# A change to a kernel

A Trainium2 kernel in raw Bass. Each change is traced through the code before it is run; then its result is given, and at the end why.

## The inputs

From the reference program:

~~~python
D_MODEL = 1024
BATCH = 1
SEQ = 256
DEPTH = 2
CHUNK = 64
EPS = 1e-6
F_MIN = 1e-6
DKA = 128
HA = D_MODEL // DKA
WA = HA * DKA
HB = 8
DKB = D_MODEL // HB
DVB = 2 * DKB
WB_QK = HB * DKB
WB_V = HB * DVB
ROPE_BASE = 10000.0
RET_GN_EPS = 1e-5
NC = 64
HC = D_MODEL // NC
WC = HC * NC
W_LORA = 64
A_LORA = 64
RWKV_GN_EPS = 64e-5
C_SHIFT = 3 * WC + 2 * W_LORA + 2 * A_LORA
IN_SIZES = (WA, WA, WA, WA, WA,
            WB_QK, WB_QK, WB_V, WB_V,
            C_SHIFT, WC,
            3 * D_MODEL)
IN_OFFSETS = tuple(int(v) for v in np.cumsum(IN_SIZES)[:-1])
N_IN = int(sum(IN_SIZES))
_first_inputs = first_inputs
_narrow_inputs = first_inputs
N_A_LAYERS = DEPTH // 2
N_B_LAYERS = DEPTH - N_A_LAYERS
D_FF = 2816
FFN_HALF = 0.5
MEM_TOKENS = 256
MEM_HEADS = 4
MEM_HEAD_DIM = 64
MEM_WIDTH = MEM_HEADS * MEM_HEAD_DIM
MIX_WIDTH = D_MODEL - MEM_WIDTH
CONV_CH = MIX_WIDTH
CONV_WIDTH = 3
MLA_HEADS = 6
QK_NOPE_DIM = 128
QK_ROPE_DIM = 64
V_HEAD_DIM = 128
Q_BLOCK = 128
def setup_inputs(seed=0):
    out = dict(first_inputs(seed))
    for name, value in second_inputs(seed + 1).items():
        if name != "x":
            out[name + "_2"] = value
    return out
def setup_inputs(seed=0):
    import zlib
    import numpy as np
    out = dict(_drawn_inputs(seed))
    spreads = {}
    factors = {'norm_g_2': 4.346,
     'mem_norm_g_2': 34.793,
     'g_mem_q_2': 42.979,
     'g_mem_k_2': 36.833,
     'g_q_lora_2': 36.054,
     'g_q_nope_2': 39.042,
     'g_q_rope_2': 63.225,
     'kv_norm_g_2': 36.483,
     'g_ckv_2': 45.263,
     'g_k_nope_2': 44.891,
     'g_k_rope_2': 57.421}
    for name, (base, spread) in spreads.items():
        noise = np.random.default_rng([zlib.crc32(name.encode()), seed]).standard_normal(out[name].shape)
        drawn = base * np.exp(spread * noise) if base else spread * noise
        out[name] = __import__('jax').numpy.asarray(drawn.astype(out[name].dtype))
    for name, factor in factors.items():
        out[name] = (out[name] * factor).astype(out[name].dtype)
    return out
~~~

## The kernel

This version passes the check below. Parts that the changes do not touch are left out, as marked.

~~~python
import math
from contextlib import ExitStack
import numpy as np
import concourse.bass as bass
from concourse import mybir
F32 = mybir.dt.float32
U32 = mybir.dt.uint32
I32 = mybir.dt.int32
ALU = mybir.AluOpType
ACT = mybir.ActivationFunctionType
AX = mybir.AxisListType
P = 128
D = 1024
T = 256
TT = T // P
KT = D // P
DEPTH = 2
HB = 8
DKA = 128
DVB = 256
HC, NC = 16, 64
C_SHIFT = 3 * D + 256
D_FF = 2816
FT = D_FF // P
MIX = 768
MLA_H = 6
QR = 64
QLORA = 384
KVLORA = 256
MEM_H, MEM_D = 4, 64
EPS = 1e-6
F_MIN = 1e-6
RET_EPS = 1e-5
RWKV_EPS = 64e-5
DECAY = math.exp(-0.5)
LEVELS = (64, 32, 16, 8, 4, 2, 1)
SLOT = 2048
SLOTS = 5
RWKV_PART, HGRN_PART, RET_PART = 11850, 5860, 5640
IN_SIZES = (D,) * 5 + (D, D, 2 * D, 2 * D) + (C_SHIFT, D, 3 * D)
IN_OFF = dict(zip(("a_q", "a_ff", "a_fb", "a_i", "a_g", "b_q", "b_k", "b_v", "b_g", "c_s", "c_g", "merge"),
# ... lines 42 to 46 left out
    for qt in range(4):
# ... lines 48 to 58 left out
    def add(name, n):
        nonlocal at
        cols[name] = at
        at += n
# ... lines 63 to 75 left out
VC, NV = vector_columns()
CF_NAMES = (("eye", P), ("rot", P), ("block_ones", P), ("ones", P), ("dist", TT * T), ("cos", T), ("sin", T),
            ("scan", T), ("causal", P), ("inv_freq", 32))
CF = {}
# ... lines 80 to 83 left out
NCF = _at
CM_NAMES = tuple((f"lvl{h}", P) for h in LEVELS) + (("dir0", T), ("dir1", T), ("first0", P), ("first1", P))
CM = {}
# ... lines 87 to 90 left out
NCM = _at
def constants():
# ... lines 93 to 95 left out
    def put(name, a):
        f[:, CF[name][0]:CF[name][0] + CF[name][1]] = a
    def mask(name, a):
        m[:, CM[name][0]:CM[name][0] + CM[name][1]] = a
    put("eye", p == c)
# ... lines 101 to 105 left out
    half = DKA // 2
# ... lines 107 to 120 left out
    def __init__(self, queue):
        self.queue, self.signals, self.value, self.end = queue, False, 0, 0.0
SIGNAL = {(a, b): {"pe": 260.0, "dve": 200.0, "act": 200.0}.get(a, 200.0)
          for a in ("pe", "dve", "act", "pool", "sp") for b in ("pe", "dve", "act", "pool", "sp")}
SIGNAL["dve", "dve"] = SIGNAL["dve", "act"] = SIGNAL["act", "dve"] = SIGNAL["act", "act"] = 130.0
TABLE = {ACT.Exp: 0, ACT.Tanh: 2, ACT.Sigmoid: 2, ACT.Sqrt: 3, ACT.Ln: 5, ACT.Silu: 18, ACT.Sin: 9}
TABLE_NS = 1283.0
class Queue:
    def __init__(self, name, sem):
        self.name, self.sem, self.items, self.last, self.fence = name, sem, [], None, []
        self.mine = None
        self.clock = 0.0
    def do(self, fn, *after, chain=False, cost=60.0):
        waits = [w for a in after for w in (a if isinstance(a, (list, tuple)) and not _is_dma(a) else [a])
                 if w is not None] + self.fence
        self.fence = []
        if chain and self.last is not None:
            waits.append(self.last)
        step = Step(self)
        self.items.append((fn, waits, step))
        self.last = self.mine = step
        step.end = self.clock = max([self.clock] + [w.end + SIGNAL[self.name, w.queue.name] for w in waits
                                                    if isinstance(w, Step)]) + cost
        return step
    def dma(self, fn, sem_value, *after):
        def start(e):
            fn(e).then_inc(sem_value[0], 16)
        self.do(start, *after)
        return sem_value
    def count(self):
        for _, waits, _ in self.items:
            for w in waits:
                if isinstance(w, Step):
                    w.signals = True
    def number(self):
        n = 0
        for _, _, step in self.items:
            n += step.signals
            step.value = n
    def emit(self, e):
        seen = {}
        for fn, waits, step in self.items:
            need = {}
            for w in waits:
# ... lines 165 to 173 left out
NO_WAIT = True
class Part:
    def __init__(self, base, size, old):
        self.base, self.size, self.old, self.at = base, size, old, base
def _is_dma(a):
    return isinstance(a, tuple) and len(a) == 2 and isinstance(a[1], int)
class Program:
    def __init__(self, nc, ctx, t):
        self.nc, self.ctx, self.t = nc, ctx, t
        def sb(name, n, dt=F32):
            return ctx.enter_context(nc.sbuf_tensor(name, [P, n], dt))
        def sem(name):
            return ctx.enter_context(nc.semaphore(name))
# ... lines 187 to 202 left out
        self.arena_t = sb("arena", self.arena_size)
        self.banks = [ctx.enter_context(nc.psum_tensor(f"bank{i}", [P, 512], F32)) for i in range(8)]
# ... lines 205 to 210 left out
    def arena(self, part=None):
        if part is None:
            part = Part(0, self.arena_size, [q.last for q in (self.pe, self.dve, self.act, self.pool)])
        self.part = part
        part.at = part.base
        old = [w for w in part.old if w is not None]
        for q in (self.dve, self.act, self.pool):
            q.fence += old
        self.scratch_free = old
# ... lines 220 to 248 left out
    def take(self, *shape):
        n = int(np.prod(shape))
        p = self.part
        assert p.at + n <= p.base + p.size, (p.at, n, p.base, p.size)
        a = self.arena_t[:, p.at:p.at + n]
        p.at += n
        return _view(a, shape)
    def bank(self):
        i, readers = self.bank_list.pop(0)
        return i, self.banks[i][:, :], readers
    def release(self, i, *steps):
        self.bank_list.append((i, list(steps)))
    def const(self, name):
        o, n = CF[name]
        return self.cf[:, o:o + n]
    def mask(self, name):
        o, n = CM[name]
        return self.cm[:, o:o + n]
    def col(self, name, i=0):
        o = VC[name] + i
        return self.vec[:, o:o + 1]
    def load(self, dst, src, *after):
        s = self.sem(f"load{self.n_misc}")
        self.n_misc += 1
        return self.sp.dma(lambda e: e.dma_start(dst, src), (s, 16), *after)
    def weights(self, tensor, offset, kt, n):
        i, reader = self.slot_list.pop(0)
        self.slot_uses[i] += 1
        w = kt * n
        dst = self.ring[:, i * SLOT:i * SLOT + w]
        src = tensor[offset:offset + P * w].rearrange("(p f) -> p f", p=P)
        loaded = self.sp.dma(lambda e: e.dma_start(dst, src), (self.slot_sem[i], 16 * self.slot_uses[i]),
                             reader)
        return i, dst.rearrange("p (k n) -> p k n", k=kt), loaded
    def slot_done(self, i):
        self.slot_list.append((i, self.pe.last))
    def mm(self, out, lhsT, rhs, start, stop, *after):
        return self.pe.do(lambda e: e.matmul(out, lhsT, rhs, start=start, stop=stop, skip_group_check=True), *after,
                          cost=_free(out) / 0.6)
    def transpose(self, out, in_, *after):
        eye = self.const("eye")
        return self.pe.do(lambda e: e.transpose(out, in_, eye), *after, cost=_free(out) / 0.6)
    def tt(self, q, out, a, b, op, *after):
        return q.do(lambda e: e.tensor_tensor(out, a, b, op), *after, chain=True, cost=_dve(out))
    def ts(self, q, out, a, s1, op0, s2=None, op1=None, after=()):
        if op1 is None:
            return q.do(lambda e: e.tensor_scalar(out, a, s1, None, op0), *after, chain=True,
                        cost=_dve(out))
        return q.do(lambda e: e.tensor_scalar(out, a, s1, s2, op0, op1), *after, chain=True,
                    cost=_dve(out))
    def stt(self, out, a, s, b, op0, op1, *after):
        return self.dve.do(lambda e: e.scalar_tensor_tensor(out, a, s, b, op0, op1), *after, chain=True,
                           cost=_dve(out))
    def pcopy(self, out, mask, data, *after):
        return self.dve.do(lambda e: e.copy_predicated(out, mask, data), *after, chain=True, cost=_dve(out))
    def reduce(self, out, in_, op, *after):
        return self.dve.do(lambda e: e.tensor_reduce(out, in_, AX.X, op), *after, chain=True, cost=_dve(in_))
    def activation(self, out, in_, func, *after, bias=None, scale=1.0, accum=None):
        kw = {}
        if bias is not None:
            kw["bias"] = bias
        if accum is not None:
            kw["accum_out"] = accum
        load = func in TABLE and TABLE[func] != self.table and not (func == ACT.Tanh and self.table == 0)
        if load:
            self.table = TABLE[func]
        return self.act.do(lambda e: e.activation(out, in_, func, scale=scale, **kw), *after, chain=True,
                           cost=_act(out) + (TABLE_NS if load else 0.0))
    def silu(self, out, bank, last):
        s = self.activation(out, bank, ACT.Sigmoid, last)
        return self.tt(self.dve, out, out, bank, ALU.mult, s)
    def copy(self, q, out, in_, *after):
        if q is self.act:
            return q.do(lambda e: e.copy(out, in_), *after, chain=True, cost=_act(out))
        return q.do(lambda e: e.tensor_copy(out, in_), *after, chain=True, cost=_dve(out))
    def memset(self, q, out, v, *after):
        return q.do(lambda e: e.memset(out, v), *after, chain=True)
    def rstd(self, out, in_, scale, eps, *after):
        s = self.ts(self.dve, out, in_, scale, ALU.mult, eps, ALU.add, after=after)
        r = self.activation(out, out, ACT.Sqrt, s)
        return self.dve.do(lambda e: e.reciprocal(out, out), r, chain=True, cost=6 * _dve(out))
def _free(a):
    n = 1
    for s in a.shape[1:]:
        n *= s
    return n
def _dve(a):
    return (_free(a) + 66) / 0.96
def _act(a):
    return (_free(a) + 75) / 1.2
def _view(a, shape):
    if len(shape) == 1:
        return a
    names = "abcdef"[:len(shape)]
    return a.rearrange(f"p ({' '.join(names)}) -> p {' '.join(names)}",
                       **{n: s for n, s in zip(names, shape)})
def norm_features(g, src, gain, out, out_read, after=()):
    sq = g.take(TT, D)
    ss = g.take(TT)
# ... lines 348 to 354 left out
    for k0 in range(0, KT, 2):
        b, bank, free = g.bank()
# ... lines 357 to 370 left out
def transpose_features(g, tile, n_tiles, gain, out, ready):
    done = None
    out_free = g.pe.mine
    for k0 in range(0, n_tiles, 2):
        b, bank, free = g.bank()
# ... lines 376 to 383 left out
    return done
def project_features(g, weight, x, x_ready, n_tiles, evacuate, kt=KT, c0=0, done=True):
    slot, w, loaded = weight
    for k0 in range(0, n_tiles, 2):
        b, bank, free = g.bank()
        m = min(2, n_tiles - k0)
        for j in range(m):
            for k in range(kt):
                c = c0 + (k0 + j) * P
                last = g.mm(bank[:, j * T:(j + 1) * T], w[:, k, c:c + P], x[:, k, :], k == 0, k == kt - 1,
                            free, loaded, x_ready)
                if k % 4 == 3 and (j, k) != (m - 1, kt - 1):
                    yield NO_WAIT
        if k0 + 2 >= n_tiles and done:
            g.slot_done(slot)
        evacuate(b, bank.rearrange("p (j t) -> p j t", j=2)[:, 0:m, :], k0, last)
        yield NO_WAIT
def project_tokens(g, weight, x, x_ready, n, evacuate, kt=KT, c0=0, done=True):
    slot, w, loaded = weight
    for t in range(TT):
        b, bank, free = g.bank()
        for k in range(kt):
            last = g.mm(bank[:, 0:n], x[:, k, t * P:(t + 1) * P], w[:, k, c0:c0 + n], k == 0, k == kt - 1,
                        free, loaded, x_ready)
            if k % 2 == 1 and k != kt - 1:
                yield NO_WAIT
        if t == TT - 1 and done:
            g.slot_done(slot)
        evacuate(b, bank[:, 0:n], t, last)
        yield NO_WAIT
def drain(gen):
    for _ in gen:
        pass
# ... lines 417 to 422 left out
    mx, tot = small[:, 96:112], small[:, 112:128]
# ... lines 424 to 436 left out
    def __init__(self, g, l):
        self.g, self.l = g, l
        self.off, at = {}, 0
        for name, _, n in w_in_chunks():
            self.off[name] = (at, n)
            at += P * KT * n
    def w(self, name):
        at, n = self.off[name]
        return self.g.weights(self.g.t[f"w_in{self.l}"], at, KT, n)
def rwkv_codes(g, ly, h_ready):
    drain(shifted(g, ly, ly.w("codes"), 24, 2, g.codes, h_ready))
    return g.activation(g.codes[:, 0, :], g.codes[:, 0, :], ACT.Tanh, g.shift_done)
def shifted(g, ly, weight, tile0, n_tiles, out, h_ready, c0=0, done=True):
    l = ly.l
    def evacuate(b, bank, k0, last):
# ... lines 452 to 463 left out
    yield from project_features(g, weight, g.hT3, h_ready, n_tiles, evacuate, c0=c0, done=done)
def rwkv_quarter(g, ly, qt, h_ready):
    l, dve, pool, act = ly.l, g.dve, g.pool, g.act
    NT, NH = 2, 4
    tile0 = qt * NT
    r, k, v, kk, bonus = (g.take(NT, T) for _ in range(5))
    vt = g.take(TT, NT * P)
    o = g.take(TT, NT * P)
    gate = g.take(NT, T)
# ... lines 473 to 478 left out
    score = g.take(NH, 4, P)
    prod, x, xT = (z.rearrange("p n (c s) -> p (n c) s", c=TT) for z in (sig, bm, ex))
# ... lines 481 to 489 left out
    def gate_evacuate(b, bank, k0, last):
        g.release(b, g.silu(gate, bank, last))
    yield from project_features(g, ly.w(f"c_g{qt}"), g.hT3, h_ready, NT, gate_evacuate)
    for t in range(TT):
        b, bank, free = g.bank()
        for n in range(NT):
            tr = g.transpose(bank[:, n * P:(n + 1) * P], v[:, n, t * P:(t + 1) * P], free, v_ready)
        vt_ready = g.copy(act, vt[:, t, :], bank[:, 0:NT * P], tr)
# ... lines 498 to 503 left out
        b, bank, free = g.bank()
        bank = bank.rearrange("p (j t) -> p j t", j=2)
# ... lines 506 to 511 left out
    for d in range(2):
# ... lines 513 to 548 left out
        g.ts(dve, mid, tot, 0.5, ALU.mult)
        g.tt(dve, bm3, bm3, mid.unsqueeze(2).to_broadcast([P, NT * TT, P]), ALU.subtract)
        prev = g.tt(dve, sig3, bm3, sig3, ALU.subtract)
        mid2 = mid.rearrange("p (n c) -> p n c", c=TT)
# ... lines 553 to 565 left out
        ops_ready = g.tt(dve, a, a, bm, ALU.mult, e4)
        cleared = g.memset(pool, score, 0.0, scores_read)
        yield
        for step, c in enumerate((0, 1) if d == 0 else (1, 0)):
            cs = slice(c * P, (c + 1) * P)
            wave_free = g.pe.mine
            g.copy(dve, x, g.const("eye").unsqueeze(1).to_broadcast([P, NH, P]), wave_free)
            xs = g.copy(dve, xT, g.const("eye").unsqueeze(1).to_broadcast([P, NH, P]))
            for h in range(NH):
                n, rows = h // 2, slice(64 * (h % 2), 64 * (h % 2) + 64)
# ... lines 576 to 578 left out
                m = g.mm(bank[:, T:2 * T], kd[rows, n, cs], pair, True, True)
                s = g.pcopy(score[:, h, :, :].rearrange("p (q s) t -> p q (s t)", q=2),
                            g.mask(f"dir{d}").unsqueeze(1).to_broadcast([P, 2, T]),
                            bank.rearrange("p (q f) -> p q f", q=2), m, cleared, wave_free)
                g.release(b, s)
                if h % 2 == 1:
                    yield
            score_ready = s
            xq = x.rearrange("p (n q) t -> p q n t", q=2)
            for par in range(2):
                rows = slice(64 * par, 64 * par + 64)
                b, bank, free = g.bank()
                bank = bank[:, 0:NT * P]
                for n in range(NT):
                    m = g.mm(bank[:, n * P:(n + 1) * P], kr[rows, n, c, 0, :], a[rows, n, cs],
                             True, True, free, ops_ready)
                s = g.pcopy(xq[:, par, :, :], g.mask(f"first{d}").unsqueeze(1).to_broadcast([P, NT, P]),
                            bank.rearrange("p (h t) -> p h t", h=NT), m, xs)
                g.release(b, s)
            grown = g.pcopy(xT, g.mask("lvl1").unsqueeze(1).to_broadcast([P, NH, P]), score[:, :, 0, :], xs)
            yield
            for lv in (2, 4, 8, 16, 32, 64):
                b, bank, free = g.bank()
                for h in range(NH):
                    m = g.mm(bank[:, h * P:(h + 1) * P], score[:, h, 0, :], x[:, h, :], True, True,
                             free, grown, score_ready)
                pr = g.copy(act, prod, bank.rearrange("p (h t) -> p h t", h=NH), m)
                g.release(b, pr)
                yield
                mask = g.mask(f"lvl{lv}").unsqueeze(1).to_broadcast([P, NH, P])
                if lv < 64:
                    bx, bankx, free = g.bank()
                    for h in range(NH):
                        mx = g.mm(bankx[:, h * P:(h + 1) * P], xT[:, h, :], prod[:, h, :], True, True, free, pr)
                bt, bankt, free = g.bank()
                for h in range(NH):
                    m = g.mm(bankt[:, h * P:(h + 1) * P], prod[:, h, :], xT[:, h, :], True, True, free, pr)
                if lv < 64:
                    s = g.pcopy(x, mask, bankx.rearrange("p (h t) -> p h t", h=NH), mx)
                    g.release(bx, s)
                grown = g.pcopy(xT, mask, bankt.rearrange("p (h t) -> p h t", h=NH), m)
                g.release(bt, grown)
                yield
            b, bank, free = g.bank()
            for h in range(NH):
                n, hs = h // 2, slice(h * 64, h * 64 + 64)
                if step == 1 and h % 2 == 0:
                    g.mm(bank[:, n * P:(n + 1) * P], kr[:, n, c, 0, :], state[:, n, :], True, False, free, state_ready)
                m = g.mm(bank[:, hs], score[:, h, 2, :], vt[:, c, hs], step == 0, True, free, vt_ready)
            s = g.copy(act, rhs, bank[:, 0:NT * P], m)
            g.release(b, s)
            yield
            b, bank, free = g.bank()
            for h in range(NH):
                hs = slice(h * 64, h * 64 + 64)
                m = g.mm(bank[:, hs], xT[:, h, :], rhs[:, hs], True, True, free, s, grown)
            w_ready = g.copy(act, w_, bank[:, 0:NT * P], m)
            g.release(b, w_ready)
            yield
            b, bank, free = g.bank()
            for h in range(NH):
                n, hs = h // 2, slice(h * 64, h * 64 + 64)
                if step == 1 and h % 2 == 0:
                    g.mm(bank[:, n * P:(n + 1) * P], kr[:, n, c, 1, :], state[:, n, :], True, False, free)
                g.mm(bank[:, hs], score[:, h, 3, :], vt[:, c, hs], step == 0, False, free)
                m = g.mm(bank[:, hs], score[:, h, 1, :], w_[:, hs], False, True, w_ready)
            if d == 0:
                s = g.copy(dve, o[:, c, :], bank[:, 0:NT * P], m)
# ... lines 647 to 649 left out
            yield
            if step == 0:
                for src, dst in ((kd, ktok), (a, atok)):
                    b, bank, free = g.bank()
                    for n in range(NT):
                        tr = g.transpose(bank[:, n * P:(n + 1) * P], src[:, n, cs], free, ops_ready)
                    tok = g.copy(act, dst, bank[:, 0:NT * P], tr)
                    g.release(b, tok)
                b, bank, free = g.bank()
                for n in range(NT):
                    ns = slice(n * P, (n + 1) * P)
                    g.mm(bank[:, ns], ktok[:, ns], vt[:, c, ns], True, False, free, tok)
                    m = g.mm(bank[:, ns], atok[:, ns], w_[:, ns], False, True)
                for n in range(NT):
                    for q in range(2):
                        rows = slice(64 * q, 64 * q + 64)
                        state_ready = g.ts(dve, state[rows, n, rows], bank[rows, n * P + 64 * q:n * P + 64 * q + 64],
                                           phi[rows, n:n + 1], ALU.mult, after=(m, state_zero, e4))
                g.release(b, state_ready)
                yield
    for n in range(NT):
        s = g.ts(dve, bonus[:, n, :], bonus[:, n, :], g.col(f"r_k{l}", tile0 + n), ALU.mult)
    for n0 in range(0, NT, 2):
        b, bank, free = g.bank()
        bank = bank.rearrange("p (j t) -> p j t", j=2)
        for j in range(2):
            m = g.mm(bank[:, j, :], g.const("block_ones"), bonus[:, n0 + j, :], True, True, free, s)
        bs = g.tt(dve, bonus[:, n0:n0 + 2, :], bank, v[:, n0:n0 + 2, :], ALU.mult, m)
        g.release(b, bs)
    yield
    o3 = o.rearrange("p t (h v) -> p (t h) v", v=NC)
    s3 = _view(kr.rearrange("p a b c d -> p (a b c d)")[:, 0:TT * NT * P], (TT * NH, NC))
    normed = center_scale(g, o3, s3, mean, var, NC, RWKV_EPS)
    finish_mixer(g, lambda n, t: o[:, t, n * P:(n + 1) * P], NT, f"ln_g{l}", f"ln_b{l}", tile0, bonus, gate,
                 "c", normed)
def center_scale(g, o3, s3, mean, var, width, eps):
    dve, shape = g.dve, list(o3.shape)
    g.reduce(mean, o3, ALU.add)
    g.ts(dve, mean, mean, 1.0 / width, ALU.mult)
    g.tt(dve, o3, o3, mean.unsqueeze(2).to_broadcast(shape), ALU.subtract)
    g.tt(dve, s3, o3, o3, ALU.mult)
    g.reduce(var, s3, ALU.add)
    g.rstd(var, var, 1.0 / width, eps)
    return g.tt(dve, o3, o3, var.unsqueeze(2).to_broadcast(shape), ALU.mult)
def finish_mixer(g, tile, n_tiles, gain, shift, t0, bonus, gate, branch, ready):
    dve = g.dve
    yT = g.y_of[branch]
    for n0 in range(0, n_tiles, 2):
        b, bank, free = g.bank()
        for j in range(2):
            for t in range(TT):
                tr = g.transpose(bank[:, j * T + t * P:j * T + (t + 1) * P], tile(n0 + j, t), free, ready)
        y = yT[:, t0 + n0:t0 + n0 + 2, :]
        for j in range(2):
            src = bank[:, j * T:(j + 1) * T]
            if shift is None:
                s = g.ts(dve, y[:, j, :], src, g.col(gain, t0 + n0 + j), ALU.mult, after=(tr, g.y_read[branch]))
            else:
                s = g.ts(dve, y[:, j, :], src, g.col(gain, t0 + n0 + j), ALU.mult,
                         g.col(shift, t0 + n0 + j), ALU.add, after=(tr, g.y_read[branch]))
        g.release(b, s)
        if bonus is not None:
            g.tt(dve, y, y, bonus[:, n0:n0 + 2, :], ALU.add)
        g.y_ready[branch] = g.tt(dve, y, y, gate[:, n0:n0 + 2, :], ALU.mult)
def hgrn_quarter(g, ly, qt, h_ready):
    l, dve, pool, act = ly.l, g.dve, g.pool, g.act
    NH = 2
    q, kf, kb, bf, bb = (g.take(NH, T) for _ in range(5))
    vt = g.take(TT, NH * P)
    gate = g.take(NH, T)
    q_, k_ = g.take(NH, T), g.take(NH, T)
    at = g.take(TT, NH, P)
# ... lines 722 to 725 left out
    def q_evacuate(b, bank, k0, last):
        g.release(b, g.silu(q[:, k0:k0 + 2, :], bank, last))
    yield from project_features(g, ly.w(f"a_q{qt}"), g.hT3, h_ready, NH, q_evacuate)
    q_ready = dve.mine
    for d, (name, key, b_) in enumerate((("a_ff", kf, bf), ("a_fb", kb, bb))):
        def f_evacuate(b, bank, k0, last, d=d, key=key, b_=b_):
            g.activation(b_[:, k0:k0 + 2, :], bank, ACT.Sigmoid, last)
            s = g.activation(key[:, k0:k0 + 2, :], bank, ACT.Sigmoid, scale=-1.0)
            g.release(b, s)
            for n in (k0, k0 + 1):
                i = d * 8 + qt * NH + n
                g.ts(dve, b_[:, n, :], b_[:, n, :], g.omlb[:, l, i:i + 1], ALU.mult, g.lb[:, l, i:i + 1], ALU.add,
                     after=(s, g.lb_ready))
                g.ts(dve, b_[:, n, :], b_[:, n, :], F_MIN, ALU.max)
                g.ts(dve, key[:, n, :], key[:, n, :], g.omlb[:, l, i:i + 1], ALU.mult)
        yield from project_features(g, ly.w(f"{name}{qt}"), g.hT3, h_ready, NH, f_evacuate)
    s2 = dve.mine
    def v_evacuate(b, bank, t, last):
        g.release(b, g.copy(act, vt[:, t, :], bank, last))
    yield from project_tokens(g, ly.w(f"a_i{qt}"), g.hT3, h_ready, NH * P, v_evacuate)
    vt_ready = act.mine
    def g_evacuate(b, bank, k0, last):
        g.release(b, g.silu(gate[:, k0:k0 + 2, :], bank, last))
    yield from project_features(g, ly.w(f"a_g{qt}"), g.hT3, h_ready, NH, g_evacuate)
    lf = g.activation(bf, bf, ACT.Ln, s2)
# ... lines 751 to 754 left out
        for src, dst, w in ((bf, k_, lf), (bb, tmp, lb)):
# ... lines 756 to 768 left out
    def scaled(level, old):
        if level == P:
            q4, k4 = (z.rearrange("p n (c s) -> p n c s", c=TT) for z in (q_, k_))
            g.copy(dve, q4[:, :, 0, :], bb4[:, :, 0, :], old)
            g.copy(dve, q4[:, :, 1, :], bf4[:, :, 1, :])
            wf = totf.rearrange("p (n c) -> p n c", c=TT)[:, :, 0:1].to_broadcast([P, NH, P])
            g.tt(dve, k4[:, :, 0, :], wf, bf4[:, :, 0, :], ALU.subtract)
            wb = totb.rearrange("p (n c) -> p n c", c=TT)[:, :, 1:2].to_broadcast([P, NH, P])
            s = g.tt(dve, k4[:, :, 1, :], wb, bb4[:, :, 1, :], ALU.subtract)
            first, second = (lambda z: z.rearrange("p n (c s) -> p n c s", c=TT)[:, :, 0, :]), \
                            (lambda z: z.rearrange("p n (c s) -> p n c s", c=TT)[:, :, 1, :])
        else:
            nb = NH * T // (2 * level)
            def split(z):
                return z.rearrange("p n t -> p (n t)").rearrange("p (b s h) -> p b s h", s=2, h=level)
            def first(z):
                return split(z)[:, :, 0, :]
            def second(z):
                return split(z)[:, :, 1, :]
            rf = first(bf)[:, :, level - 1:level].to_broadcast([P, nb, level])
            rb = second(bb)[:, :, 0:1].to_broadcast([P, nb, level])
            g.tt(dve, first(q_), first(bb), rb, ALU.subtract, old)
            g.tt(dve, second(q_), second(bf), rf, ALU.subtract)
            yield
            g.tt(dve, first(k_), rf, first(bf), ALU.subtract)
            s = g.tt(dve, second(k_), rb, second(bb), ALU.subtract)
        yield
        e1 = g.activation(q_, q_, ACT.Exp, s)
        e2 = g.activation(k_, k_, ACT.Exp)
        g.tt(dve, q_, q_, q, ALU.mult, e1, q_ready)
        yield
        g.tt(dve, first(k_), first(k_), first(kf), ALU.mult, e2)
        g.tt(dve, second(k_), second(k_), second(kb), ALU.mult)
    yield
    both = k_
    s = g.tt(dve, both, kf, kb, ALU.add)
    b, bank, free = g.bank()
    bk = bank.rearrange("p (t h i) -> p t h i", t=TT, h=NH)
    for t in range(TT):
        for h in range(NH):
            m = g.mm(bk[:, t, h, :], both[:, h, t * P:(t + 1) * P], q[:, h, t * P:(t + 1) * P],
                     True, True, free, s, q_ready)
    s_ = g.copy(act, at, bk, m)
    g.release(b, s_)
    diag = s_
    yield
    for level in (P,) + LEVELS:
        yield from scaled(level, m)
        ready = dve.mine
        b, bank, free = g.bank()
        bk = bank.rearrange("p (t h i) -> p t h i", t=TT, h=NH)
        for t in range(TT):
            i = 1 - t if level == P else t
            for h in range(NH):
                m = g.mm(bk[:, t, h, :], k_[:, h, t * P:(t + 1) * P], q_[:, h, i * P:(i + 1) * P],
                         True, True, free, ready)
        if level == P:
            cross_ready = s = g.copy(act, cross, bk, m)
        else:
            mask = g.mask(f"lvl{level}").unsqueeze(1).to_broadcast([P, TT * NH, P])
            s = g.pcopy(at.rearrange("p t h i -> p (t h) i"), mask, bk.rearrange("p t h i -> p (t h) i"), m, diag)
        g.release(b, s)
        yield
    at_ready = s
    for t in range(TT):
        b, bank, free = g.bank()
        for h in range(NH):
            hs = slice(h * P, (h + 1) * P)
            g.mm(bank[:, hs], at[:, t, h, :], vt[:, t, hs], True, False, free, at_ready, vt_ready, cross_ready)
            m = g.mm(bank[:, hs], cross[:, 1 - t, h, :], vt[:, 1 - t, hs], False, True)
        s = g.copy(act, o[:, t, :], bank[:, 0:NH * P], m)
        g.release(b, s)
    o3 = o.rearrange("p t (h v) -> p (t h) v", v=P)
    sq = q_.rearrange("p n t -> p (n t)").rearrange("p (h v) -> p h v", v=P)
    yield
    g.tt(dve, sq, o3, o3, ALU.mult, s)
    g.reduce(ss, sq, ALU.add)
    g.rstd(ss, ss, 1.0 / DKA, EPS)
    n = g.tt(dve, o3, o3, ss.unsqueeze(2).to_broadcast([P, TT * NH, P]), ALU.mult)
    finish_mixer(g, lambda k, t: o[:, t, k * P:(k + 1) * P], NH, f"hgrn_g{l}", None, qt * NH, None, gate,
                 "a", n)
def retention_quarter(g, ly, qt, h_ready):
    l, dve, pool, act = ly.l, g.dve, g.pool, g.act
    NH = 2
    q, k, rot = (g.take(NH, T) for _ in range(3))
    vt = g.take(TT, NH * DVB)
    gate = g.take(2 * NH, T)
    gam = [rot, g.take(TT, T)]
    sc = gam
    o = g.take(TT, NH * DVB)
    sq = _view(g.arena_t[:, g.part.base:g.part.base + 2 * NH * T], (TT * NH, DVB))
    mean, var = g.take(TT * NH), g.take(TT * NH)
    for name, dst in (("b_q", q), ("b_k", k)):
        def rot_evacuate(b, bank, k0, last, dst=dst):
            s = g.copy(act, dst[:, k0:k0 + 2, :], bank, last)
            g.release(b, s)
            b, bank, free = g.bank()
            bank = bank.rearrange("p (j t) -> p j t", j=2)
            for j in range(2):
                m = g.mm(bank[:, j, :], g.const("rot"), dst[:, k0 + j, :], True, True, free, s)
            z, y = dst[:, k0:k0 + 2, :], rot[:, k0:k0 + 2, :]
            g.tt(dve, y, bank, g.const("sin").unsqueeze(1).to_broadcast([P, 2, T]), ALU.mult, m)
            g.release(b, dve.last)
            g.tt(dve, z, z, g.const("cos").unsqueeze(1).to_broadcast([P, 2, T]), ALU.mult, m)
            g.tt(dve, z, z, y, ALU.add)
        yield from project_features(g, ly.w(f"{name}{qt}"), g.hT3, h_ready, NH, rot_evacuate)
    rotated = dve.mine
    for s_ in range(2):
        def v_evacuate(b, bank, t, last, s_=s_):
            g.release(b, g.copy(act, vt[:, t, s_ * 256:(s_ + 1) * 256], bank, last))
        yield from project_tokens(g, ly.w(f"b_v{qt}{s_}"), g.hT3, h_ready, 256, v_evacuate)
    vt_ready = act.mine
    for s_ in range(2):
        def g_evacuate(b, bank, k0, last, s_=s_):
            g.release(b, g.silu(gate[:, s_ * 2:s_ * 2 + 2, :], bank, last))
        yield from project_features(g, ly.w(f"b_g{qt}{s_}"), g.hT3, h_ready, 2, g_evacuate)
    for h in range(NH):
        log_gamma = math.log1p(-2.0 ** (-5.0 - (qt * NH + h)))
        ge = g.activation(gam[h].rearrange("p a b -> p (a b)"), g.const("dist"), ACT.Exp, rotated, scale=log_gamma)
        b, bank, free = g.bank()
        bank = bank.rearrange("p (j t) -> p j t", j=2)
        for j in range(TT):
            m = g.mm(bank[:, j, :], k[:, h, j * P:(j + 1) * P], q[:, h, :], True, True, free, rotated)
        yield
        s = g.stt(sc[h], bank, DKA ** -0.5, gam[h], ALU.mult, ALU.mult, m, ge)
        g.release(b, s)
        b, bank, free = g.bank()
        bank = bank.rearrange("p (t v) -> p t v", t=TT)
        for t in range(TT):
            for j in range(TT):
                m = g.mm(bank[:, t, :], sc[h][:, j, t * P:(t + 1) * P], vt[:, j, h * DVB:(h + 1) * DVB],
                         j == 0, j == TT - 1, free, s, vt_ready)
        os_ = g.copy(act, o[:, :, h * DVB:(h + 1) * DVB], bank, m)
        g.release(b, os_)
        yield
    o3 = o.rearrange("p t (h v) -> p (t h) v", v=DVB)
    dve.fence += [os_]
    normed = center_scale(g, o3, sq, mean, var, DVB, RET_EPS)
    finish_mixer(g, lambda n, t: o[:, t, n * P:(n + 1) * P], 2 * NH, f"ret_g{l}", f"ret_b{l}", qt * 2 * NH, None, gate,
                 "b", normed)
def branch_out(g, ly, branch, br, wname, kts, h_ready):
    dve = g.dve
    gates = g.take(2, T)
    part = g.take(2, T)
    n_chunks = kts // KT
    m = None
    for s_ in range(4):
        def m_evacuate(b, bank, k0, last):
            g.release(b, g.activation(gates, bank, ACT.Sigmoid, last, dve.mine))
        yield from project_features(g, ly.w(f"m{br}{s_}"), g.hT3, h_ready, 2, m_evacuate)
        gt = g.act.mine
        b, bank, free = g.bank()
        for c in range(n_chunks):
            slot, w, loaded = g.weights(g.t[wname], (s_ * n_chunks + c) * P * KT * 256, KT, 256)
            for j in range(2):
                for k in range(KT):
                    m = g.mm(bank[:, j * T:(j + 1) * T], w[:, k, j * P:(j + 1) * P],
                             g.y_of[branch][:, c * KT + k, :], k == 0 and c == 0 and j == 0,
                             k == KT - 1 and c == n_chunks - 1, free, loaded, g.y_ready[branch])
                    if k % 4 == 3 and (j, k) != (1, KT - 1):
                        yield NO_WAIT
            g.slot_done(slot)
            if c < n_chunks - 1:
                yield NO_WAIT
        bk = bank.rearrange("p (j t) -> p j t", j=2)
        mixed = g.mixT3[:, 2 * s_:2 * s_ + 2, :]
        if s_ not in g.mix_started:
            g.mix_started.add(s_)
            s = g.tt(dve, mixed, bk, gates, ALU.mult, m, gt, g.mix_read)
        else:
            s = g.tt(dve, part, bk, gates, ALU.mult, m, gt)
            g.tt(dve, mixed, mixed, part, ALU.add)
        g.release(b, s)
        yield NO_WAIT
    g.y_read[branch] = m
def into_residual(g, wname, src, k_tiles, scale, ready):
    held = [g.bank() for _ in range(4)]
    for k0 in range(0, k_tiles, 2):
# ... lines 947 to 954 left out
    for i, (b, bank, _) in enumerate(held):
# ... lines 956 to 969 left out
        ly = Layer(g, l)
        g.arena()
        h_ready = norm_features(g, g.x3, f"norm_g{l}", g.hT3, g.pe.last, after=(ready,))
# ... lines 973 to 987 left out
def final_norm(g, ready):
    g.arena()
    gain, sq, ss = g.take(D), g.take(TT, D), g.take(TT)
    gl = g.load(gain, g.t["final_g"].partition_broadcast(P), g.scratch_free)
    for t in range(TT):
        s = g.activation(sq[:, t, :], g.x3[:, t, :], ACT.Square, ready, accum=ss[:, t:t + 1])
    g.rstd(ss, ss, 1.0 / D, EPS, s)
    for t in range(TT):
        r = g.stt(g.x3[:, t, :], g.x3[:, t, :], ss[:, t:t + 1], gain, ALU.mult, ALU.mult, gl)
    return r
def banks_of(stage, *args, **kw):
    out = []
    for _ in stage(*args, lambda *bank: out.append(bank), **kw):
        while out:
            yield out.pop(0)
    while out:
        yield out.pop(0)
def ffn(g, name, gain, ready):
    g.arena()
    h_ready = norm_features(g, g.x3, gain, g.hT3, g.pe.last, after=(ready,))
# ... lines 1008 to 1011 left out
        def evacuate(b, bank, k0, last, c=c):
            s = g.activation(silu[c % 2], bank[:, 0, :], ACT.Silu, last, used[c % 2])
            used[c % 2] = g.tt(g.dve, act_t[:, c, :], silu[c % 2], bank[:, 1, :], ALU.mult, s)
            g.release(b, used[c % 2])
        drain(project_features(g, g.weights(g.t[name + "w13"], c * P * KT * 256, KT, 256), g.hT3, h_ready, 2,
                               evacuate))
    return into_residual(g, name + "w2", act_t, FT, 0.5, g.dve.last)
def head_norm_features(g, src, n_tiles, ones, width, gain, out, sq, rs, ready, gain_step=0):
    dve = g.dve
    s = g.tt(dve, sq, src, src, ALU.mult, ready)
    for n0 in range(0, n_tiles, 2):
        b, bank, free = g.bank()
        m_ = min(2, n_tiles - n0)
        bk = bank.rearrange("p (j t) -> p j t", j=2)[:, 0:m_, :]
        for j in range(m_):
            m = g.mm(bk[:, j, :], g.const(ones), sq[:, n0 + j, :], True, True, free, s)
        g.rstd(rs[:, n0:n0 + m_, :], bk, 1.0 / width, EPS, m)
        g.release(b, dve.last)
    return g.stt(out, src, g.col(gain), rs, ALU.mult, ALU.mult)
def softmax_rows(g, bank, n, p, stat, scale, m, bias=None):
    mx, sm = stat[:, 0:1], stat[:, 1:2]
    g.reduce(mx, bank, ALU.max, m)
    s = g.ts(g.dve, mx, mx, -scale, ALU.mult)
    e = g.activation(p, bank, ACT.Exp, s, bias=mx, scale=scale, accum=sm)
    g.dve.do(lambda q: q.reciprocal(sm, sm), e, chain=True)
    return e, g.ts(g.dve, p, p, sm, ALU.mult)
# ... lines 1038 to 1087 left out
    for b, bank, k0, last in banks_of(project_features, g, g.weights(g.t["w_mem"], l * P * KT * 512, KT, 256),
                                      mT, m_ready, 2):
# ... lines 1090 to 1092 left out
    for b, bank, t, last in banks_of(project_tokens, g, g.weights(g.t["w_mem"], (2 * l + 1) * P * KT * 256, KT, 256),
                                     mT, m_ready, 256):
# ... lines 1095 to 1097 left out
def conv_mixer(g, h_ready, yT, mem_kT, mem_v, kv_ready):
    dve = g.dve
    CT = MIX // P
# ... lines 1101 to 1108 left out
        for b, bank, k0, last in banks_of(project_features, g, wt, g.hT3, h_ready, 2):
# ... lines 1110 to 1132 left out
def rope_tables(g):
# ... lines 1134 to 1159 left out
    return a
def token_norm(g, src, groups, width, ss, sq, gain, out, ready):
    g.tt(g.dve, sq, src, src, ALU.mult, ready)
    g.reduce(ss, sq, ALU.add)
    g.rstd(ss, ss, 1.0 / width, EPS)
    shape = list(src.shape)
    s = g.tt(g.dve, out, src, ss.unsqueeze(2).to_broadcast(shape), ALU.mult)
    if gain is not None:
        s = g.tt(g.dve, out, out, gain.unsqueeze(1).to_broadcast(shape), ALU.mult)
    return s
def rope(g, z, heads, t, out, tmp, rope_ready):
    dve = g.dve
    cos = g.cos_t[:, t, :].unsqueeze(1).to_broadcast([P, heads, 32])
    sin = g.sin_t[:, t, :].unsqueeze(1).to_broadcast([P, heads, 32])
    z1, z2 = z[:, :, 0:32], z[:, :, 32:64]
    o1, o2 = out[:, :, 0:32], out[:, :, 32:64]
    g.tt(dve, o1, z1, cos, ALU.mult, rope_ready)
    g.tt(dve, tmp, z2, sin, ALU.mult)
    g.tt(dve, o1, o1, tmp, ALU.subtract)
    g.tt(dve, o2, z2, cos, ALU.mult)
    g.tt(dve, tmp, z1, sin, ALU.mult)
    return g.tt(dve, o2, o2, tmp, ALU.add)
# ... lines 1182 to 1184 left out
    h_ready = norm_features(g, g.x3, "kv_g", g.hT3, g.pe.last, after=(ready,))
# ... lines 1186 to 1196 left out
        for b, bank, t, last in banks_of(project_tokens, g, wt, g.hT3, h_ready, n_):
# ... lines 1198 to 1205 left out
    b, bank, free = g.bank()
# ... lines 1207 to 1210 left out
    for b, bank, k0, last in banks_of(project_features, g, g.weights(g.t["w_ukv"], 0, 2, MIX), ckvT, ck, MLA_H, kt=2):
# ... lines 1212 to 1216 left out
        for b, bank, t, last in banks_of(project_tokens, g, (slot, w, loaded), ckvT, ck, n_, kt=2, c0=c0, done=n_ == 256):
# ... lines 1218 to 1238 left out
        for b, bank, t, last in banks_of(project_tokens, g, wt, g.hT3, h_ready, n_):
            s = g.copy(g.act, cq[:, t, c0:c0 + n_], bank, last)
            g.release(b, s)
    for b, bank, k0, last in banks_of(project_features, g, g.weights(g.t["mla_in"], P * KT * QLORA, KT, 256), g.hT3,
                                              h_ready, 2):
# ... lines 1244 to 1249 left out
        for b, bank, k0, last in banks_of(project_features, g, wt, cqT, cr, nt, kt=3):
# ... lines 1251 to 1256 left out
    for b, bank, t, last in banks_of(project_tokens, g, wt, cqT, cr, MLA_H * QR, kt=3):
# ... lines 1258 to 1264 left out
    for k0 in range(0, 3, 2):
        b, bank, free = g.bank()
# ... lines 1267 to 1297 left out
        b, bank, free = g.bank()
# ... lines 1299 to 1319 left out
        h_ready = norm_features(g, g.x3, f"n2_1{l}", g.hT3, g.pe.last, after=(ready,))
# ... lines 1321 to 1327 left out
def build(nc, t, out, stop=None, dbg=None):
    with ExitStack() as ctx:
        g = Program(nc, ctx, t)
        g.codes_t = ctx.enter_context(nc.sbuf_tensor("codes", [P, 2 * T], F32))
        g.mu_t = ctx.enter_context(nc.sbuf_tensor("mu_rest", [P, 26], F32))
        g.pos_i = ctx.enter_context(nc.sbuf_tensor("positions_i", [P, TT], I32))
        g.rope_t = ctx.enter_context(nc.sbuf_tensor("rope", [P, 2 * TT * 32], F32))
# ... lines 1335 to 1338 left out
        g.x3, g.hT3 = _view(g.x[:, :], (TT, D)), _view(g.hT[:, :], (KT, T))
# ... lines 1340 to 1363 left out
        def _(e):
            g.sp.emit(e)
            e.wait_ge(stored, 16)
        @block.tensor
        def _(e):
            g.pe.emit(e)
        @block.vector
        def _(e):
            g.dve.emit(e)
        @block.scalar
        def _(e):
            g.act.emit(e)
        @block.gpsimd
        def _(e):
            g.pool.emit(e)
def _tiles(w, k0, k1, c0, c1):
    return w[k0:k1, c0:c1].reshape((k1 - k0) // P, P, c1 - c0).transpose(1, 0, 2).ravel()
def _cols(v):
    return v.reshape(-1, P).T
# ... lines 1383 to 1391 left out
    def put(name, v):
        c = _cols(v)
        vec[:, VC[name]:VC[name] + c.shape[1]] = c
# ... lines 1395 to 1446 left out
STOP = None
def kernel(**inputs):
    import concourse.bacc as _bacc
    from concourse.bass_utils import run_bass_kernel_spmd as _run
    nc = _bacc.Bacc("TRN2", target_bir_lowering=False, num_devices=1)
    arrays = layout(inputs)
    t = {k: nc.dram_tensor(f"in_{k}", v.shape, mybir.dt.from_np(v.dtype), kind="ExternalInput").ap()
         for k, v in arrays.items()}
    out = nc.dram_tensor("out", (T, D), F32, kind="ExternalOutput").ap()
    build(nc, t, out, stop=STOP)
    r = _run(nc, [{f"in_{k}": v for k, v in arrays.items()}], core_ids=[0])
    return r.results[0]["out"].reshape(1, T, D)
~~~

## The check

Each version is built for the chip and then run in the instruction-level simulator with its race detector on. The run must end, and the outputs must be finite and agree with the reference within bounds. A version can fail by a data race, a semaphore race, a deadlock, NaN or inf, wrong values, a read of memory that it has not written, or a refusal by the build. The simulator fills memory that was never written with NaN and refuses most reads of bytes that still belong to an earlier tile. The race detector takes semaphore waits and drains, with what follows from them, as order. Queue order serves between TensorE's matmuls and transposes, except in the row-tile case below; on another engine it does not order a compute instruction's write after an earlier compute instruction's read, whatever the distance. It also counts as data races, when nothing orders them, two engines on one PSUM bank and 32-partition quadrant, reads included; two matmuls from different row tiles of one tiling mode into one bank and quadrant; and two Pool instructions in which different Q7 cores both read or both write the same 16 partitions, the cores being counted from each operand's start partition. A wait on an engine's compute instruction covers its earlier compute instructions. Most reads of SBUF or PSUM bytes last written under another tensor's name are refused, padding included.

## Change 1, to the kernel above

~~~diff
--- before.py
+++ after.py
@@ -582,7 +582,7 @@
                             bank.rearrange("p (q f) -> p q f", q=2), m, cleared, wave_free)
                 g.release(b, s)
                 if h % 2 == 1:
-                    yield
+                    yield NO_WAIT
             score_ready = s
             xq = x.rearrange("p (n q) t -> p q n t", q=2)
             for par in range(2):
@@ -595,43 +595,49 @@
                 s = g.pcopy(xq[:, par, :, :], g.mask(f"first{d}").unsqueeze(1).to_broadcast([P, NT, P]),
                             bank.rearrange("p (h t) -> p h t", h=NT), m, xs)
                 g.release(b, s)
+            x_grown = s
             grown = g.pcopy(xT, g.mask("lvl1").unsqueeze(1).to_broadcast([P, NH, P]), score[:, :, 0, :], xs)
             yield
-            for lv in (2, 4, 8, 16, 32, 64):
-                b, bank, free = g.bank()
-                for h in range(NH):
-                    m = g.mm(bank[:, h * P:(h + 1) * P], score[:, h, 0, :], x[:, h, :], True, True,
-                             free, grown, score_ready)
-                pr = g.copy(act, prod, bank.rearrange("p (h t) -> p h t", h=NH), m)
-                g.release(b, pr)
-                yield
-                mask = g.mask(f"lvl{lv}").unsqueeze(1).to_broadcast([P, NH, P])
-                if lv < 64:
-                    bx, bankx, free = g.bank()
-                    for h in range(NH):
-                        mx = g.mm(bankx[:, h * P:(h + 1) * P], xT[:, h, :], prod[:, h, :], True, True, free, pr)
-                bt, bankt, free = g.bank()
-                for h in range(NH):
-                    m = g.mm(bankt[:, h * P:(h + 1) * P], prod[:, h, :], xT[:, h, :], True, True, free, pr)
-                if lv < 64:
-                    s = g.pcopy(x, mask, bankx.rearrange("p (h t) -> p h t", h=NH), mx)
-                    g.release(bx, s)
-                grown = g.pcopy(xT, mask, bankt.rearrange("p (h t) -> p h t", h=NH), m)
-                g.release(bt, grown)
-                yield
             b, bank, free = g.bank()
             for h in range(NH):
                 n, hs = h // 2, slice(h * 64, h * 64 + 64)
                 if step == 1 and h % 2 == 0:
                     g.mm(bank[:, n * P:(n + 1) * P], kr[:, n, c, 0, :], state[:, n, :], True, False, free, state_ready)
                 m = g.mm(bank[:, hs], score[:, h, 2, :], vt[:, c, hs], step == 0, True, free, vt_ready)
-            s = g.copy(act, rhs, bank[:, 0:NT * P], m)
-            g.release(b, s)
-            yield
+            rhs_ready = g.copy(act, rhs, bank[:, 0:NT * P], m)
+            g.release(b, rhs_ready)
+            yield NO_WAIT
+            for lv in (2, 4, 8, 16, 32, 64):
+                nb = P // (2 * lv)
+                def half(z, q):
+                    return z.rearrange("p h (b q s) -> p h b q s", q=2, s=lv)[:, :, :, q, :]
+                def packed(bank):
+                    return bank[:, 0:NH * 64].rearrange("p (h b s) -> p h b s", h=NH, s=lv)
+                mask = g.mask(f"lvl{lv}").unsqueeze(1).to_broadcast([P, NH, P])
+                src, dst = half(x, d), half(xT, 1 - d)
+                b, bank, free = g.bank()
+                for h in range(NH):
+                    m = g.mm(packed(bank)[:, h], score[:, h, 0, :], src[:, h], True, True, free, x_grown, score_ready)
+                pr = g.copy(act, half(prod, d), packed(bank), m)
+                g.release(b, pr)
+                yield
+                if lv < 64:
+                    bx, bankx, free = g.bank()
+                    for h in range(NH):
+                        mx = g.mm(packed(bankx)[:, h], xT[:, h, :], half(prod, d)[:, h], True, True, free, pr, grown)
+                bt, bankt, free = g.bank()
+                for h in range(NH):
+                    m = g.mm(packed(bankt)[:, h], prod[:, h, :], dst[:, h], True, True, free, pr, grown)
+                if lv < 64:
+                    x_grown = g.pcopy(src, half(mask, d), packed(bankx), mx)
+                    g.release(bx, x_grown)
+                grown = g.pcopy(dst, half(mask, 1 - d), packed(bankt), m)
+                g.release(bt, grown)
+                yield
             b, bank, free = g.bank()
             for h in range(NH):
                 hs = slice(h * 64, h * 64 + 64)
-                m = g.mm(bank[:, hs], xT[:, h, :], rhs[:, hs], True, True, free, s, grown)
+                m = g.mm(bank[:, hs], xT[:, h, :], rhs[:, hs], True, True, free, rhs_ready, grown)
             w_ready = g.copy(act, w_, bank[:, 0:NT * P], m)
             g.release(b, w_ready)
             yield
@@ -669,6 +675,7 @@
                 yield
     for n in range(NT):
         s = g.ts(dve, bonus[:, n, :], bonus[:, n, :], g.col(f"r_k{l}", tile0 + n), ALU.mult)
+    yield
     for n0 in range(0, NT, 2):
         b, bank, free = g.bank()
         bank = bank.rearrange("p (j t) -> p j t", j=2)
@@ -680,7 +687,8 @@
     o3 = o.rearrange("p t (h v) -> p (t h) v", v=NC)
     s3 = _view(kr.rearrange("p a b c d -> p (a b c d)")[:, 0:TT * NT * P], (TT * NH, NC))
     normed = center_scale(g, o3, s3, mean, var, NC, RWKV_EPS)
-    finish_mixer(g, lambda n, t: o[:, t, n * P:(n + 1) * P], NT, f"ln_g{l}", f"ln_b{l}", tile0, bonus, gate,
+    yield
+    yield from finish_mixer(g, lambda n, t: o[:, t, n * P:(n + 1) * P], NT, f"ln_g{l}", f"ln_b{l}", tile0, bonus, gate,
                  "c", normed)
 def center_scale(g, o3, s3, mean, var, width, eps):
     dve, shape = g.dve, list(o3.shape)
@@ -711,6 +719,7 @@
         if bonus is not None:
             g.tt(dve, y, y, bonus[:, n0:n0 + 2, :], ALU.add)
         g.y_ready[branch] = g.tt(dve, y, y, gate[:, n0:n0 + 2, :], ALU.mult)
+        yield NO_WAIT
 def hgrn_quarter(g, ly, qt, h_ready):
     l, dve, pool, act = ly.l, g.dve, g.pool, g.act
     NH = 2
@@ -802,6 +811,7 @@
     yield
     both = k_
     s = g.tt(dve, both, kf, kb, ALU.add)
+    yield
     b, bank, free = g.bank()
     bk = bank.rearrange("p (t h i) -> p t h i", t=TT, h=NH)
     for t in range(TT):
@@ -815,6 +825,7 @@
     for level in (P,) + LEVELS:
         yield from scaled(level, m)
         ready = dve.mine
+        yield
         b, bank, free = g.bank()
         bk = bank.rearrange("p (t h i) -> p t h i", t=TT, h=NH)
         for t in range(TT):
@@ -845,7 +856,8 @@
     g.reduce(ss, sq, ALU.add)
     g.rstd(ss, ss, 1.0 / DKA, EPS)
     n = g.tt(dve, o3, o3, ss.unsqueeze(2).to_broadcast([P, TT * NH, P]), ALU.mult)
-    finish_mixer(g, lambda k, t: o[:, t, k * P:(k + 1) * P], NH, f"hgrn_g{l}", None, qt * NH, None, gate,
+    yield
+    yield from finish_mixer(g, lambda k, t: o[:, t, k * P:(k + 1) * P], NH, f"hgrn_g{l}", None, qt * NH, None, gate,
                  "a", n)
 def retention_quarter(g, ly, qt, h_ready):
     l, dve, pool, act = ly.l, g.dve, g.pool, g.act
@@ -858,22 +870,23 @@
     o = g.take(TT, NH * DVB)
     sq = _view(g.arena_t[:, g.part.base:g.part.base + 2 * NH * T], (TT * NH, DVB))
     mean, var = g.take(TT * NH), g.take(TT * NH)
+    copied = []
+    def rotate(z, s):
+        b, bank, free = g.bank()
+        bank = bank.rearrange("p (j t) -> p j t", j=2)
+        for j in range(2):
+            m = g.mm(bank[:, j, :], g.const("rot"), z[:, j, :], True, True, free, s)
+        g.tt(dve, rot, bank, g.const("sin").unsqueeze(1).to_broadcast([P, 2, T]), ALU.mult, m)
+        g.release(b, dve.last)
+        g.tt(dve, z, z, g.const("cos").unsqueeze(1).to_broadcast([P, 2, T]), ALU.mult, m)
+        return g.tt(dve, z, z, rot, ALU.add)
     for name, dst in (("b_q", q), ("b_k", k)):
-        def rot_evacuate(b, bank, k0, last, dst=dst):
-            s = g.copy(act, dst[:, k0:k0 + 2, :], bank, last)
-            g.release(b, s)
-            b, bank, free = g.bank()
-            bank = bank.rearrange("p (j t) -> p j t", j=2)
-            for j in range(2):
-                m = g.mm(bank[:, j, :], g.const("rot"), dst[:, k0 + j, :], True, True, free, s)
-            z, y = dst[:, k0:k0 + 2, :], rot[:, k0:k0 + 2, :]
-            g.tt(dve, y, bank, g.const("sin").unsqueeze(1).to_broadcast([P, 2, T]), ALU.mult, m)
-            g.release(b, dve.last)
-            g.tt(dve, z, z, g.const("cos").unsqueeze(1).to_broadcast([P, 2, T]), ALU.mult, m)
-            g.tt(dve, z, z, y, ALU.add)
-        yield from project_features(g, ly.w(f"{name}{qt}"), g.hT3, h_ready, NH, rot_evacuate)
-    rotated = dve.mine
+        def qk_evacuate(b, bank, k0, last, dst=dst):
+            copied.append(g.copy(act, dst, bank, last))
+            g.release(b, copied[-1])
+        yield from project_features(g, ly.w(f"{name}{qt}"), g.hT3, h_ready, NH, qk_evacuate)
     for s_ in range(2):
+        rotated = rotate((q, k)[s_], copied[s_])
         def v_evacuate(b, bank, t, last, s_=s_):
             g.release(b, g.copy(act, vt[:, t, s_ * 256:(s_ + 1) * 256], bank, last))
         yield from project_tokens(g, ly.w(f"b_v{qt}{s_}"), g.hT3, h_ready, 256, v_evacuate)
@@ -889,9 +902,9 @@
         bank = bank.rearrange("p (j t) -> p j t", j=2)
         for j in range(TT):
             m = g.mm(bank[:, j, :], k[:, h, j * P:(j + 1) * P], q[:, h, :], True, True, free, rotated)
-        yield
         s = g.stt(sc[h], bank, DKA ** -0.5, gam[h], ALU.mult, ALU.mult, m, ge)
         g.release(b, s)
+        yield
         b, bank, free = g.bank()
         bank = bank.rearrange("p (t v) -> p t v", t=TT)
         for t in range(TT):
@@ -904,7 +917,8 @@
     o3 = o.rearrange("p t (h v) -> p (t h) v", v=DVB)
     dve.fence += [os_]
     normed = center_scale(g, o3, sq, mean, var, DVB, RET_EPS)
-    finish_mixer(g, lambda n, t: o[:, t, n * P:(n + 1) * P], 2 * NH, f"ret_g{l}", f"ret_b{l}", qt * 2 * NH, None, gate,
+    yield
+    yield from finish_mixer(g, lambda n, t: o[:, t, n * P:(n + 1) * P], 2 * NH, f"ret_g{l}", f"ret_b{l}", qt * 2 * NH, None, gate,
                  "b", normed)
 def branch_out(g, ly, branch, br, wname, kts, h_ready):
     dve = g.dve
~~~

### Trace

1. The diff, in order.
 - The `yield` inside the score loop becomes `yield NO_WAIT`. It touches no buffer.
 - `x_grown = s` names the last `xq` copy.
 - The rhs block (reads `score[:, h, 2, :]`, `vt`, `kr`, `state`; writes `rhs`) moves in front of the level loop.
 - The level loop works on half the columns: `half(x, d)`, `half(xT, 1 - d)`, `half(prod, d)`, with packed 256-column PSUM outputs.
 - The final solve waits on `rhs_ready, grown`.
 - `finish_mixer` becomes a generator with three callers changed to `yield from`; several yields are added.
 - HGRN gets yields before its matmuls.
 - Retention moves the rotation of `q` and `k` into `rotate`, run after both projections, and moves one yield.

2. Halves: is the right side kept? For d=0 the score has sources on partitions and targets on the free axis. `x` comes from `kr` as lhsT and `a` as rhs, so it is target by source, lower triangular. For lv=2, nb=32, the update lies in rows of the second half and columns of the first: `half(x, 0)` takes q=0. `xT` is upper, so columns of the second half: q=1 = 1-d. For d=1 both swap. At lv=16 nb=4 and at lv=64 nb=1; NH*nb*lv = 4*64 = 256 each time, which is `NH * 64`. The halves agree.

3. Does the unwritten half of `prod` spoil a value? `pr` writes only `half(prod, d)`, yet `g.mm(packed(bankt)[:, h], prod[:, h, :], dst[:, h], ...)` reads all 128 columns as lhsT. A column of lhsT gives an output row, so the stale columns spoil only rows in half 1-d. `dst` has columns in half 1-d, and assuming the `lvl` mask marks opposite halves of one block (its definition is left out; the old code used it for both `x` and `xT`), it picks rows in half d. Spoiled rows are thus discarded. The bytes are the old `sig` view of the arena, same tensor, written by `prev = g.tt(dve, sig3, ...)`. This closes, subject to the left-out mask.

4. Operands. `half` gives three free dims (h, b, s); `mask` has step 0 on h, so three remain. The Trainium skill's Vector pages speak of three 3-D patterns, and its SBUF page takes the partitions apart from the later dims. Scalar copies use the same shape. A matmul output per head is 64 contiguous columns in one bank. Nothing illegal shows.

5. Waits of the level loop.
 - lv=2: the first matmul reads `src` and waits `x_grown` (the par=1 copy; the Vector chain covers par=0 and the eye copy) and `score_ready`.
 - `mx` and `m` wait `pr, grown`, which orders `prod` and `xT`.
 - `x_grown` writes `src` after `mx`, which is later on TensorE than the matmul that read `src`. `grown` writes `dst` after `m`, behind `mx`.
 - lv=4: `pr` rewrites `prod` after this level's `m`, later than all lv=2 readers on TensorE.
 - lv=64: no `mx`; the first matmul waits the `x_grown` of lv=32. The new waits hold.

6. The moved rhs block. Who orders the read of `score[:, h, 2, :]`? Its writer is `s = g.pcopy(score[:, h, :, :]...)` on the Vector engine, and `score_ready = s` is h=3's copy. The moved line is `m = g.mm(bank[:, hs], score[:, h, 2, :], vt[:, c, hs], step == 0, True, free, vt_ready)`. It lists `free` and `vt_ready` only. In the old order six levels stood before it on TensorE, and their first matmul waited `grown, score_ready`. That wait now comes after the read.

7. Do earlier TensorE waits cover it? The matmuls just before are `kr[rows, n, c, 0, :]` by `a`, waiting `free, ops_ready`; `ops_ready` precedes the score writes. The score matmuls' own bank waits precede their copies. For step 1, `state_ready` belongs to step 0, before the step 1 score copies. `vt_ready` is an early Scalar copy. None covers it.

8. Does `free` cover it through the bank list? With all eight banks in the list, say 0 to 7: heads take 0,1,2,3 and append each; the two `par` passes take 4 and 5; the rhs takes 6. Bank 6 carries a release older than head 0. To meet head 3's release at the rhs pop with seven banks circulating, about four further pops must fall in the one `yield` before the rhs. Other stages may do this, or may put a matmul waiting on a later Vector step there. The interleaving code is left out, so cover at some places cannot be excluded.

9. How many places must be covered? Four quarters, two directions, two steps: 16 in a layer. `branch_out` and projections wait on loads, bank releases and `y_ready`, none of them necessarily a new Vector step. Nothing in the rwkv code enforces the order; it would have to fall out by accident at every place. The Vector engine has four 512-column predicated copies to do while TensorE has only four 128-column matmuls before this read, so the overlap is real in time as well.

10. `rhs` itself: the Scalar write waits `m`, which is later on TensorE than the previous solve that read `rhs`. `rhs_ready` is then awaited by the solve. Good.

11. Retention. `copied[0]` and `copied[1]` are the copies of `q` and `k`. `rotate` uses `rot` on the Vector chain only; the PSUM bank is released at `dve.last` after the sin product, its only reader. `rotated` ends as k's last add, covering q's by the chain. `ge` writes `gam[0]` = `rot` after `rotated`. The score matmuls wait `rotated`. The moved yield leaves `s` awaited by the second matmul.

12. HGRN and `finish_mixer`. `ready` is taken before the added yield, so it still names its own step. Each printed caller iterates the generator, and `y_ready` is set before each yield. Inside `finish_mixer` every transpose waits `ready`. No fault.

13. Weighing. The half-column algebra, the riskiest-looking part, holds. The remaining fault is the rhs matmul reading `score` with no wait on its Vector writer, at 16 places a layer, covered only if interleaved work happens to supply a wait each time. The forecast is a data race on SBUF, met before any comparison of values.

Verdict before the run: it fails with a data race (chance of passing: 25 in 100).

### Result

The version failed with a data race.

~~~text
RaceCondition: Single-core race (core 0)
READ(arena) without proper synchronization with prior op WRITE(arena) which is Pool instruction #6, but this READ is only synchronized with Pool instructions through #4.
Prior Instruction I-22085 :  PL Memset wait:S[pool_done]>=1 out=[dt.float32@arena_set+9472:[[23430, 128], [1, 2048]]] mode=Const constant=0  update:S[pool_done]++1
Current Instruction I-1015 :  PE Matmult wait:S[dve_done]>=74 out=[dt.float32@bank4_set:[[512, 128], [1, 64]]] in=[dt.float32@arena_set+2560:[[23430, 128], [1, 64]], dt.float32@arena_set+9728:[[23430, 128], [1, 128]]] start_tensor_calc=True stop_tensor_calc=True tile_size=(128, 128) tile_position=(0, 0) 
~~~

## Trying a fix

Step 6 found it. The matmul's 128-column operand at +9728 is `score[:, 0, 2, :]`, 256 past `score`'s base +9472, cleared by Pool instruction #6. The PE covers Pool only through #4. Adding `score_ready` at the moved read supplies the copies, which wait for `cleared`.

~~~diff
--- before.py
+++ after.py
@@ -604,5 +604,5 @@
                 if step == 1 and h % 2 == 0:
                     g.mm(bank[:, n * P:(n + 1) * P], kr[:, n, c, 0, :], state[:, n, :], True, False, free, state_ready)
-                m = g.mm(bank[:, hs], score[:, h, 2, :], vt[:, c, hs], step == 0, True, free, vt_ready)
+                m = g.mm(bank[:, hs], score[:, h, 2, :], vt[:, c, hs], step == 0, True, free, vt_ready, score_ready)
             rhs_ready = g.copy(act, rhs, bank[:, 0:NT * P], m)
             g.release(b, rhs_ready)
~~~

`score_ready` is the last score copy; the Vector chain puts all four heads and, through `cleared`, the memset before the read. The step is already queued and already awaited in the level loop, so no cycle arises and no space is taken. Later score reads follow on TensorE. What could still surface is a race hidden by this one, from the left-out interleaving or aliases, or a wrong half under the left-out masks. A pass is likely. Chance of passing: 85 in 100.

The patched version passed the check.

The run confirms that the wait on `score_ready` closes the race; the patched version passed in the simulator and was not run on a chip. It cures the fault and keeps the whole change. Heads 0 to 2 wait for head 3's copy, which is more than each needs. The printed code shows no other place to mend. The pass does not prove each hunk alone.

## Why change 1 failed

The check takes semaphore waits and drains, with what follows from them, as order between engines. The Trainium skill's page "Trainium Architecture — The Big Picture" states that the engines run in parallel and synchronize only through semaphores. Before the change the first level's matmul waited `grown, score_ready`, and the rhs matmuls followed it on TensorE's queue; the move took that cover away. A chip would be exposed to the same stale read of `score`; not run.

The trace in hindsight. Step 6 decided it: the moved matmul "lists `free` and `vt_ready` only".

Step 6 is incomplete in "Its writer is `s = g.pcopy(score[:, h, :, :]...)`": the Pool memset writes the same bytes first, and the message names that write. One missing wait leaves both unordered. Step 7 has the same gap in "`ops_ready` precedes the score writes": that holds for the copies, but the memset lists only `scores_read`, so the printed code does not order it after `ops_ready`.

Step 9 is false in "TensorE has only four 128-column matmuls before this read": for step 1 a `state[:, n, :]` matmul also precedes it, and later heads' score matmuls can run beside the first copies.

Step 3 rested on left-out masks, step 8 on left-out interleaving. The result settles step 8 at one place: `free` did not cover it. Step 8 is also false in "in the one `yield` before the rhs": the `yield NO_WAIT` after head 3 lies between that release and the rhs pop as well, though whether other stages run there is left out.

The patched version's pass supports the half-column algebra, the stale `prod` columns and the operand shapes in the simulator. Step 13 named no second fault, and none showed.

To carry over. When a matmul block is moved ahead of another on TensorE, list the waits that the block left behind carried for every operand, and name all writers of each operand, a clearing memset on Pool included.
